# A change to a kernel

A Trainium2 kernel in raw Bass. Each change is traced through the code before it is run; then its result is given, and at the end why.

## The inputs

From the reference program:

~~~python
D_MODEL = 1024
BATCH = 1
SEQ = 256
DEPTH = 2
N_MIXERS = 2
N_ATTN_LAYERS = (DEPTH + 1) // 2
N_MLSTM_LAYERS = DEPTH // 2
DA_HEADS = 8
DA_HEAD_DIM = 64
DA_V_DIM = 2 * DA_HEAD_DIM
DA_PROJ = 3 * DA_HEADS * 2 * DA_HEAD_DIM
Q_BLOCK = 128
REL_BUCKETS = 32
REL_MAX_DIST = 128
ML_HEADS = 4
ML_V_DIM = D_MODEL // ML_HEADS
ML_QK_DIM = ML_V_DIM // 2
ML_CHUNK = 64
CONV_WIDTH = 4
ML_QK_WIDTH = 2 * ML_HEADS * ML_QK_DIM
ML_V_WIDTH = ML_HEADS * ML_V_DIM
ML_PROJ = ML_QK_WIDTH + 2 * ML_V_WIDTH + 2 * ML_HEADS
D_FF = 4 * D_MODEL
EPS = 1e-6
DEPTH_2 = 1
PLE_DIM = 256
RET_HEADS = 4
RET_QK_DIM = 256
RET_V_DIM = 512
RET_CHUNK = 128
MLA_HEADS = 8
MLA_NOPE_DIM = 128
MLA_ROPE_DIM = 64
MLA_QK_DIM = MLA_NOPE_DIM + MLA_ROPE_DIM
MLA_V_DIM = 128
MLA_Q_LORA = 384
MLA_KV_LORA = 256
ATTN_BLOCK = 128
D_FF_2 = 4 * D_MODEL
ROPE_BASE = 10000.0
RMS_EPS = 1e-6
RET_QK_W = RET_HEADS * RET_QK_DIM
RET_V_W = RET_HEADS * RET_V_DIM
MLA_V_W = MLA_HEADS * MLA_V_DIM
def setup_inputs(seed=0):
    out = dict(first_inputs(seed))
    for name, value in second_inputs(seed + 1).items():
        if name != "x":
            out[name + "_2"] = value
    return out
def setup_inputs(seed=0):
    import zlib
    import numpy as np
    out = dict(_drawn_inputs(seed))
    spreads = {}
    factors = {'mlstm_b_i': 64.0,
     'mlstm_conv_b': 8.0,
     'mlstm_head_norm': 2.814,
     'ret_norm_2': 10.796,
     'q_lat_norm_2': 8.0,
     'kv_lat_norm_2': 4.75,
     'q_norm_2': 8.0,
     'k_norm_2': 8.0,
     'norm_ple_2': 146.935,
     'norm_mlp_2': 3.539}
    for name, (base, spread) in spreads.items():
        noise = np.random.default_rng([zlib.crc32(name.encode()), seed]).standard_normal(out[name].shape)
        drawn = base * np.exp(spread * noise) if base else spread * noise
        out[name] = __import__('jax').numpy.asarray(drawn.astype(out[name].dtype))
    for name, factor in factors.items():
        out[name] = (out[name] * factor).astype(out[name].dtype)
    return out
~~~

## The kernel

This version passes the check below. Parts that the changes do not touch are left out, as marked.

~~~python
import math
from contextlib import ExitStack
import numpy as np
import concourse.bass as bass
from concourse import mybir
F32 = mybir.dt.float32
F32R = mybir.dt.float32r
BF16 = mybir.dt.bfloat16
I32 = mybir.dt.int32
ALU = mybir.AluOpType
ACT = mybir.ActivationFunctionType
AXIS = mybir.AxisListType.X
P = 128
S = 256
TT = S // P
D = 1024
DC = D // P
# ... lines 18 to 23 left out
AHEAD = 6
AHEAD_0 = AHEAD - 1
DA_H, DA_D = 8, 64
ML_H, ML_QK, ML_V = 4, 128, 256
CONV = 4
RET_H, RET_QK, RET_V = 4, 256, 512
MLA_H, NOPE, ROPE = 8, 128, 64
# ... lines 31 to 50 left out
def constants():
# ... lines 52 to 66 left out
    mask = np.concatenate([np.zeros((P, P)), causal, causal], axis=1)
# ... lines 68 to 72 left out
def schedule(w):
# ... lines 74 to 80 left out
    def chunks(name, first, last):
        g, c = groups[name], first
        while c < last:
            n = min(g["per"], last - c)
            src = g["weight"][g["rows"] + c * P:g["rows"] + (c + n) * P, g["col"]:g["col"] + g["ncols"]]
            g["units"].append((count[0], c, n))
            stream.append(("unit", count[0], src.rearrange("(c p) n -> p c n", p=P), n, g["ncols"]))
# ... lines 88 to 97 left out
    for name, col in (("q0", 0), ("k0", D), ("q1", HALF), ("k1", D + HALF), ("v0", 2 * D), ("v1", 2 * D + HALF)):
        group(name, qkv, col, HALF, "x0", DC, 2, 0)
# ... lines 100 to 124 left out
    for name, col in (("rq0", at[0]), ("rq1", at[0] + HALF), ("rk0", at[1]), ("rk1", at[1] + HALF)):
# ... lines 126 to 161 left out
def turns():
# ... lines 163 to 168 left out
    split("x0", pairs)
# ... lines 170 to 194 left out
    for name in ("rq0", "rq1", "rk0", "rk1"):
# ... lines 196 to 214 left out
    for i, (name, a, d) in enumerate(order):
# ... lines 216 to 227 left out
def build(nc, w, out):
    groups, group_list, stream, mlps = schedule(w)
    turn, turn_list = turns()
    total_units = stream[-1][1] + 1
    NX = 8
    with ExitStack() as ctx:
# ... lines 234 to 249 left out
        zeros = sb("zeros", [HALF], BF16)
# ... lines 251 to 391 left out
        turn_ps = ctx.enter_context(nc.psum_tensor("turn_ps", [P, 2, HALF], F32))
# ... lines 393 to 402 left out
        turn_act = sem("turn_act")
        turn_dve = sem("turn_dve")
# ... lines 405 to 424 left out
        zeros_ready = sem("zeros_ready")
# ... lines 426 to 520 left out
        def turn_bank(name):
            return (score if name in in_score else turn_ps)[:, turn[name]["index"] % 2, :]
        def wait_turn(eng, name):
            eng.wait_ge(turn_filled, turn[name]["index"] + 1)
        OPERAND = {"x0": (a_hi, a_lo, 0), "x2": (a_hi, a_lo, 0), "x5": (a_hi, a_lo, 0), "x7": (a_hi, a_lo, 0),
# ... lines 526 to 528 left out
        SPLIT = {"x0": (a_hi, a_lo, "attn_norm", 0), "x1": (a_hi, a_lo, "mlp_norm", 0),
# ... lines 530 to 535 left out
        def split_parts(name):
            base, c0 = name.split(".")
            hi, lo, g, at = SPLIT[base]
            c0 = int(c0)
            n = turn[name]["act_end"] - turn[name]["act"]
            for j in range(n):
                c = c0 + j
                scale = None if g is None else gain(g, 0 if at is None else at + c)
                yield turn_bank(name)[:, j * S:(j + 1) * S], hi[:, c, :], lo[:, c, :], scale
        TAIL = [(0, slice(0, HALF), group_ps("pg1")[:, 0, :]), (1, slice(0, S), group_ps("pg1")[:, 1, 0:S]),
                (1, slice(S, HALF), score[:, 0, 0:S])]
        def run_group(name, each, slots=None, part=slice(None)):
            for n, unit in list(enumerate(groups[name]["units"]))[part]:
# ... lines 549 to 558 left out
        def _(sp):
            def load_x(n):
                cols = slice(2 * n * P, 2 * (n + 1) * P)
                src = w["x"][0, :, cols].rearrange("(t p) n -> p t n", p=P)
                sp.dma_start(x[:, :, cols], src).then_inc(x_loaded[n], 16)
            load_x(0)
            def load(k, src, chunks, ncols, it=None):
# ... lines 566 to 569 left out
                sp.dma_start(dst, src).then_inc(landed[k % RING], 16)
# ... lines 571 to 575 left out
            def load_down(w2, k, i, it=None):
                for u in range(4):
                    at = i * HALF + u * P if it is None else it * HALF + (u * P - HALF)
                    src = w2[at:at + P, :] if it is None else w2[bass.ds(at, P), :]
                    load(k + u, src.rearrange("p (c n) -> p c n", c=1), 1, D, it)
# ... lines 581 to 586 left out
            for item in stream:
                if item[0] == "unit":
                    _, k, src, chunks, ncols = item
                    load(k, src, chunks, ncols)
# ... lines 591 to 602 left out
            for i, (tt, c0, c1) in enumerate(parts):
# ... lines 604 to 607 left out
        def _(pe):
            seen = {"source": 0}
            next_turn = [0]
            def product(o, hi, lo, whi, wlo, start, stop):
                pe.matmul(o, hi, whi, start=start, stop=False)
                pe.matmul(o, hi, wlo, start=False, stop=False)
                return pe.matmul(o, lo, whi, start=False, stop=stop)
            def wait_source(source, c):
# ... lines 616 to 619 left out
                value = turn[name]["dve"] + j + 1
                if value > seen["source"]:
                    pe.wait_ge(turn_dve, value)
                    seen["source"] = value
            def open_turn(name):
                assert turn[name]["index"] == next_turn[0], name
                next_turn[0] += 1
                if turn[name]["index"] >= 2:
                    before = turn_list[turn[name]["index"] - 2]
                    if before["act_end"] > before["act"]:
                        pe.wait_ge(turn_act, before["act_end"])
                    if before["dve_end"] > before["dve"]:
                        pe.wait_ge(turn_dve, before["dve_end"])
                return turn_bank(name)
            def transposed(name, sources, by=ident):
                bank = open_turn(name)
                for j, src in enumerate(sources):
                    last = pe.transpose(bank[:, j * P:(j + 1) * P], src, by)
# ... lines 638 to 648 left out
            def open_pair(name):
                i = groups[name]["index"]
                if i >= 2:
                    before = group_list[i - 2]
                    if before["act"]:
                        pe.wait_ge(group_act, before["act_end"])
                    if before["dve"]:
                        pe.wait_ge(group_dve, before["dve_end"])
                return group_ps(name)
            def dense(name, slots=None, part=slice(None)):
                g = groups[name]
                ps = group_ps(name) if part.start else open_pair(name)
                hi, lo, c_at = OPERAND[g["source"]]
                ncols, last_c = g["ncols"], g["units"][-1][1] + g["units"][-1][2] - 1
                def unit(u):
                    k, c0, n = u
                    wait_source(g["source"], c0 + n - 1)
                    if name == "q0":
                        parts = [(c0 + j, tt, slice(tt * P, (tt + 1) * P), slice(j * HALF, (j + 1) * HALF))
                                 for j in range(n) for tt in range(TT)]
                        for c, tt, rows, cols in parts:
                            if k == 0 and c == tt == 0:
                                pe.wait_ge(hi_half, 1)
                            elif tt == 0 and c == max(c0, 1):
                                pe.wait_ge(hi_ready, k + 1)
                            pe.matmul(ps[:, tt, :], hi[:, c, rows], w_hi[:, k, cols], start=c == 0, stop=False)
                            pe.matmul(ps[:, tt, :], lo[:, c, rows], w_hi[:, k, cols], start=False, stop=False)
                        pe.wait_ge(lo_ready, k + 1)
                        for c, tt, rows, cols in parts:
                            last = pe.matmul(ps[:, tt, :], hi[:, c, rows], w_lo[:, k, cols], start=False,
                                             stop=c == last_c)
                        last.then_inc(unit_used, 1)
                        return
                    pe.wait_ge(lo_ready, k + 1)
                    for tt in range(TT):
                        for j in range(n):
                            c = c0 + j
                            cols = slice(j * ncols, (j + 1) * ncols)
                            rows = slice(tt * P, (tt + 1) * P)
                            last = product(ps[:, tt, 0:ncols], hi[:, c_at + c, rows], lo[:, c_at + c, rows],
                                           w_hi[:, k % RING, cols], w_lo[:, k % RING, cols], c == 0, c == last_c)
                    last.then_inc(unit_used, 1)
                run_group(name, unit, slots, part)
# ... lines 692 to 784 left out
            def warm(n):
                for _ in range(n):
                    pe.matmul(score[:, 0, :], zeros[:, 0:P], zeros[:, :], start=True, stop=True)
            pe.wait_ge(zeros_ready, 1)
# ... lines 789 to 816 left out
            def da_score(h):
# ... lines 818 to 822 left out
                pe.wait_ge(turn_act, turn["k0b" if h < 4 else "k1b"]["act_end"])
# ... lines 824 to 831 left out
            def values(h0):
                bank = open_turn(f"av{h0}").rearrange("p (t h d) -> p t h d", t=TT, h=2)
                for h in (h0, h0 + 1):
                    pe.wait_ge(turn_act, turn[f"ap{h}"]["act_end"])
# ... lines 836 to 868 left out
            def spread(n):
                pe.wait_ge(turn_act, turn[f"gT{n}"]["act_end"])
# ... lines 871 to 944 left out
            def ret_turn(name, half):
                pe.wait_ge(ret_roped, ("rq0", "rq1", "rk0", "rk1").index(name) + 1)
                transposed(f"{name}{'ab'[half]}", [work[:, 1, tt, (2 * half + j) * P:(2 * half + j + 1) * P]
                                                   for j in range(2) for tt in range(TT)])
            def ret_score(h):
                if h >= 2:
                    pe.wait_ge(ret_decayed, h - 1)
                pe.wait_ge(turn_dve, turn["rk1b"]["dve_end"])
# ... lines 953 to 968 left out
            def mla_turn(which, part, b):
                tile, ready = (lq_sb, lq_ready) if which == "mq" else (kv, lk_ready)
                pe.wait_ge(ready, 1 if (which, part) == ("mk", "n") else 2)
                if part == "n":
                    src = [tile[:, tt, 2 * b + j, 0:NOPE] for j in range(2) for tt in range(TT)]
                else:
                    src = [rot[:, tt, 4 * b + 2 * j:4 * b + 2 * j + 2, :] for j in range(2) for tt in range(TT)]
                transposed(f"{which}{part}{b}", src)
            def mla_score(h):
# ... lines 978 to 981 left out
                pe.wait_ge(turn_act, turn["mkn3"]["act_end"])
                pe.wait_ge(turn_dve, turn["mkr1"]["dve_end"])
# ... lines 984 to 993 left out
            def mla_value(h):
                bank = open_turn(f"lv{h}")
                pe.wait_ge(turn_act, turn[f"lp{h}"]["act_end"])
# ... lines 997 to 1013 left out
            dense("rk1", {2: lambda: ret_turn("rk0", 0), 3: lambda: ret_turn("rk0", 1)})
            dense("uq0")
            dense("uq1", {1: lambda: ret_turn("rk1", 0)})
            dense("uq2", {1: lambda: ret_turn("rk1", 1)})
# ... lines 1018 to 1079 left out
        def _(act):
# ... lines 1081 to 1084 left out
            def square_sum(src, total, cols, done, value):
# ... lines 1086 to 1088 left out
                act.activation(junk[:, cols], src, ACT.Square, accum_out=total).then_inc(done, 1)
# ... lines 1090 to 1101 left out
            def split_turn(name):
                wait_turn(act, name)
                for src, hi, _, scale in split_parts(name):
                    if scale is None:
                        act.activation(hi, src, ACT.Copy).then_inc(turn_act, 1)
                    else:
                        act.activation(hi, src, ACT.Copy, scale=scale).then_inc(turn_act, 1)
# ... lines 1109 to 1120 left out
            def dense(name, slots=None, part=slice(None), ahead=AHEAD):
                run_group(name, lambda u: split_until(u[0] + ahead), slots, part)
            def empty(name, outs, func=ACT.Copy, scales=None):
                wait_group(act, name)
                for tt in range(TT):
# ... lines 1126 to 1129 left out
                    else:
                        act.activation(outs[tt], ps, func, scale=scales[tt]).then_inc(group_act, 1)
            def row_norm(v):
                return [rstd[:, v, tt:tt + 1] for tt in range(TT)]
            def mlp(m, meanwhile=None):
# ... lines 1135 to 1138 left out
                def step(k, h, it=None, hi=h_hi):
# ... lines 1140 to 1149 left out
                    for i in range(2):
                        act.wait_ge(hid_ready, at(h + i + 1, it, TT))
                        act.activation(hi[:, 2 * i:2 * i + 2, :], hid[:, 2 * i:2 * i + 2, :], ACT.Copy)\
# ... lines 1153 to 1163 left out
                step(k0 + 4 + RING * (steps - 2), h0 + TT * (steps - 1), hi=e_hi)
# ... lines 1165 to 1168 left out
            act.activation(gains[:, 0:DC], turn_bank("gains0")[:, 0:DC], ACT.Copy).then_inc(turn_act, 1)
            act.wait_ge(turn_act, 1)
            split_turn("x0.0")
# ... lines 1172 to 1175 left out
            split_turn("x0.2")
            split_until(1)
            split_turn("x0.4")
            split_turn("x0.6")
            def setup_slot():
                wait_turn(act, "gains")
                act.activation(gains[:, DC:], turn_bank("gains")[:, DC:P], ACT.Copy).then_inc(turn_act, 1)
                act.wait_ge(turn_act, turn["gains"]["act_end"])
# ... lines 1184 to 1188 left out
            def da_exp(h):
                act.wait_ge(da_maxed, h + 1)
                b = h % 2
                for j, cols in enumerate((WIDE, TALL)):
# ... lines 1193 to 1197 left out
            def da_probs(h):
                wait_turn(act, f"ap{h}")
                act.activation(da_pt[:, h % 2, :], turn_bank(f"ap{h}")[:, 0:SCORE], ACT.Copy).then_inc(turn_act, 1)
            def values(h0):
                name = f"av{h0}"
                wait_turn(act, name)
                for i in range(2 * TT):
                    tt, h = i // 2, i % 2
                    square_sum(turn_bank(name)[:, i * P:(i + 1) * P], da_ss[:, h0 // 2, tt, h:h + 1], slice(0, P),
                               turn_act, turn[name]["act"] + i + 1)
            empty_qk = lambda name, n: empty(name, [qk_sb[:, n, tt, :] for tt in range(TT)], scales=row_norm(0))
            def copy_heads(name, dst, h0):
                for half in range(2):
                    turn_name = f"{name}{'ab'[half]}"
                    wait_turn(act, turn_name)
                    act.activation(dst[:, h0 + 2 * half:h0 + 2 * half + 2, :],
                                   turn_bank(turn_name).rearrange("p (h s) -> p h s", h=2), ACT.Copy)\
                        .then_inc(turn_act, 1)
# ... lines 1216 to 1248 left out
            dense("mq", {2: lambda: x_squares(2)}, slice(1, 3), AHEAD_0)
# ... lines 1250 to 1252 left out
            def gate_log():
                act.wait_ge(ml_abs, 1)
                mark(act.activation(g_exp, g_abs, ACT.Exp, scale=-1.0))
                own()
                act.activation(g_ln, g_exp, ACT.Ln, bias=1.0).then_inc(ml_ln, 1)
            def weights():
                act.wait_ge(ml_args, 2)
                for h in range(ML_H):
# ... lines 1261 to 1263 left out
                    act.activation(ml_w[:, h, P:S], spread[:, P:S], ACT.Exp, bias=g0, scale=-1.0)
                    act.activation(ml_w[:, h, TALL], ml_w[:, h, TALL], ACT.Exp, bias=g1).then_inc(ml_wexp, 1)
                act.activation(g_em, g_nm, ACT.Exp, scale=-1.0).then_inc(ml_em, 1)
            def convolve(b):
                wait_turn(act, f"conv{b}")
                for j in range(2):
                    c = 2 * b + j
                    act.activation(ml_t[:, c, :], turn_bank(f"conv{b}")[:, j * S:(j + 1) * S], ACT.Identity,
                                   scale=gain("mlstm_conv_w", (CONV - 1) * DC + c), bias=gain("mlstm_conv_b", c))\
                        .then_inc(turn_act, 1)
            def silu(b):
                act.wait_ge(turn_dve, turn[f"conv{b}"]["dve_end"])
                two = ml_t[:, 2 * b:2 * b + 2, :]
                act.activation(two, two, ACT.Silu).then_inc(ml_silu, 1)
            def ml_square(h):
                for tt in range(TT):
                    name = f"mv{h}.{tt}"
                    wait_turn(act, name)
                    act.activation(ml_n[:, tt, h, :], turn_bank(name)[:, 0:ML_V + 1], ACT.Copy).then_inc(turn_act, 1)
                    square_sum(turn_bank(name)[:, 0:ML_V], r_ss[:, tt, h:h + 1], slice(0, ML_V), turn_act,
                               turn[name]["act_end"])
# ... lines 1285 to 1287 left out
            def rows_copy(n):
# ... lines 1289 to 1292 left out
                act.activation(g_rows[0:2 * ML_H, :], turn_bank(f"gT{n}")[0:2 * ML_H, 0:S], ACT.Copy)\
                    .then_inc(turn_act, 1)
# ... lines 1295 to 1327 left out
            def lat_squares():
                act.wait_ge(group_act, groups["ckv"]["act_end"])
                for tt in range(TT):
                    for n, cols in enumerate((slice(0, Q_LORA), slice(Q_LORA, LAT))):
                        square_sum(lat_sb[:, tt, cols], lat_ss[:, n, tt:tt + 1], cols, lat_sq, 2 * tt + n + 1)
            def empty_rope(name):
                n = ("rq0", "rq1", "rk0", "rk1").index(name)
# ... lines 1335 to 1337 left out
            def mla_copy(which, b):
# ... lines 1339 to 1341 left out
                act.activation(dst, turn_bank(name).rearrange("p (h s) -> p h s", h=2), ACT.Copy,
                               scale=gain("q_norm_2" if which == "mq" else "k_norm_2", 0)).then_inc(turn_act, 1)
# ... lines 1344 to 1349 left out
            def mla_exp(h):
                act.wait_ge(l_maxed, h + 1)
                b = h % 2
                for j, cols in enumerate((WIDE, TALL)):
# ... lines 1354 to 1356 left out
            def mla_probs(h):
                wait_turn(act, f"lp{h}")
                act.activation(l_pt[:, h % 2, :], turn_bank(f"lp{h}")[:, 0:SCORE], ACT.Copy).then_inc(turn_act, 1)
            def mla_value(h):
                wait_turn(act, f"lv{h}")
                act.activation(lo_t[:, h, :], turn_bank(f"lv{h}")[:, 0:S], ACT.Copy).then_inc(turn_act, 1)
# ... lines 1363 to 1376 left out
            dense("rk1")
            empty_rope("rk1")
# ... lines 1379 to 1432 left out
            def split_mo(n):
                wait_group(act, "gr1")
                act.wait_ge(turn_act, turn["lv7"]["act_end"])
# ... lines 1436 to 1465 left out
            for i, (tt, cols, src) in enumerate(TAIL):
                act.wait_ge(tail_done, i + 1)
                act.activation(gate[:, tt, HALF + cols.start:HALF + cols.stop], src,
                               ACT.Sigmoid, scale=rstd[:, 7, tt:tt + 1]).then_inc(group_act, 1)
        @block.vector
        def _(dve):
# ... lines 1472 to 1474 left out
            def split_unit(k, it=None):
                dve.wait_ge(hi_ready, k + 1 if it is None else it * RING + (k + 1))
                n = sizes.get(k, UNIT) if it is None else UNIT
                dve.tensor_tensor(w_lo[:, k % RING, 0:n], raw[:, k % RING, 0:n], w_hi[:, k % RING, 0:n],
                                  ALU.subtract).then_inc(lo_ready, 1)
# ... lines 1480 to 1483 left out
            def dense(name, slots=None, part=slice(None), ahead=AHEAD):
                run_group(name, lambda u: split_until(u[0] + ahead), slots, part)
            def split_turn(name):
                dve.wait_ge(turn_act, turn[name]["act_end"])
                for src, hi, lo, scale in split_parts(name):
                    if scale is None:
                        dve.tensor_tensor(lo, src, hi, ALU.subtract).then_inc(turn_dve, 1)
                    else:
                        dve.scalar_tensor_tensor(lo, src, scale, hi.bitcast(F32), ALU.mult, ALU.subtract)\
                            .then_inc(turn_dve, 1)
            def copy_turn(name, dst, src):
                if turn[name]["act_end"] > turn[name]["act"]:
                    dve.wait_ge(turn_act, turn[name]["act_end"])
                else:
                    wait_turn(dve, name)
                dve.tensor_copy(dst, src).then_inc(turn_dve, 1)
# ... lines 1500 to 1503 left out
            def mlp(m, v, meanwhile=None):
# ... lines 1505 to 1508 left out
                def step(k, h, it=None, hi=h_hi, lo=h_lo):
# ... lines 1510 to 1521 left out
                    for i in range(2):
                        dve.wait_ge(hid_hi, at(h + i + 1, it, TT))
                        rows = slice(2 * i, 2 * i + 2)
                        dve.tensor_tensor(lo[:, rows, :], hid[:, rows, :], hi[:, rows, :], ALU.subtract)\
                            .then_inc(hid_lo, 1)
                def step_tail(k, it=None):
                    for u in range(2, 4):
                        split_unit(k + 12 + u, it)
                split_until(k0 + 7)
                if meanwhile:
                    meanwhile()
                step(k0, h0)
                invert(v)
                with dve.Fori(1, steps - 1) as i:
                    step(k0 - 4, h0, i)
                    step_tail(k0 - 4, i)
                step(k0 + 4 + RING * (steps - 2), h0 + TT * (steps - 1), hi=e_hi, lo=e_lo)
                split_to[0] = k0 + 8 * steps
                split_until(k0 + 8 * steps + 2)
                dve.wait_ge(inv_ready, m + 1)
            def mlp_out(m, v, n):
                if n == 0:
                    dve.wait_ge(down_half, m + 1)
                else:
                    dve.wait_ge(unit_used, mlps[m] + 8 * (FF // HALF))
                cols = slice(n * HALF, (n + 1) * HALF)
                for tt in range(TT):
                    dve.scalar_tensor_tensor(x[:, tt, cols], down[n][:, tt, :], inv_ms[:, v, tt:tt + 1],
                                             x[:, tt, cols], ALU.mult, ALU.add).then_inc(x_ready, 1)
            def mlp_end(m, v, turns_of):
                for n in range(2):
                    mlp_out(m, v, n)
                    if n == 0:
                        split_turn(f"{turns_of}.0")
                        split_turn(f"{turns_of}.2")
            def add_to_x(name, n):
                wait_group(dve, name)
                cols = slice(n * HALF, (n + 1) * HALF)
                for tt in range(TT):
                    dve.tensor_tensor(x[:, tt, cols], x[:, tt, cols], group_ps(name)[:, tt, :], ALU.add)\
                        .then_inc(x_ready, 1)
            def rotate(o1, o2, t1, t2, x1, x2, cos, sin):
                mark(dve.tensor_tensor(o1, x1, cos, ALU.mult))
                n = mark(dve.tensor_tensor(t1, x2, sin, ALU.mult))
                mark(dve.tensor_tensor(o2, x2, cos, ALU.mult))
                mark(dve.tensor_tensor(t2, x1, sin, ALU.mult))
                own(n)
                mark(dve.tensor_tensor(o1, o1, t1, ALU.subtract))
                own()
# ... lines 1571 to 1577 stand in the diff
            dve.tensor_tensor(w_lo[:, 0, HALF:], raw[:, 0, HALF:], w_hi[:, 0, HALF:], ALU.subtract)\
                .then_inc(lo_ready, 1)
            split_to[0] = 1
            split_turn("x0.2")
            split_until(1)
            split_turn("x0.4")
            split_turn("x0.6")
            def bias_slot():
                dve.wait_ge(bias_psum, 1)
                dve.tensor_copy(bias_rows[0:DA_H, :], score[0:DA_H, 0, 0:3 * P - 1]).then_inc(bias_rows_ready, 1)
            def lambda_sums():
                dve.wait_ge(lam_loaded, 64)
                mark(dve.tensor_tensor(lam_prod[0:1, :, :], lam_in[0:1, 0::2, :], lam_in[0:1, 1::2, :], ALU.mult))
                own()
                dve.tensor_reduce(lam_s[0:1, :], lam_prod[0:1, :, :], AXIS, ALU.add).then_inc(lam_sum, 1)
            def setup_slot():
                dve.wait_ge(fgain_t_loaded, 16)
                dve.wait_ge(turn_act, turn["gains"]["act_end"])
                two_norms = gains[:, GAIN["norm_mix_2"]:GAIN["norm_mix_2"] + DC]
                mark(dve.tensor_tensor(two_norms, two_norms, fgain_t[:, :], ALU.mult))
                dve.wait_ge(lam_exp, 1)
                mark(dve.scalar_tensor_tensor(neg_lam[:, :], lam_e[:, 1:2], LAMBDA_INIT, lam_e[:, 0:1],
                                              ALU.subtract, ALU.subtract))
            k_flat = turns_k[:, :, :, :].rearrange("p a t n -> p (a t n)")
            a_flat = ang[:, :, :, :].rearrange("p a t n -> p (a t n)")
            def angles():
                dve.wait_ge(pos_loaded, 32)
                mark(dve.tensor_copy(pos_f[:, :], pos_i[:, :]))
                own()
                for a in range(2):
                    for tt in range(TT):
                        mark(dve.tensor_scalar(ang[:, a, tt, :], inv[:, :], pos_f[:, tt:tt + 1], None, ALU.mult))
                own()
                for a in range(2):
                    mark(dve.tensor_scalar(turns_k[:, a, :, :], ang[:, a, :, :], 1 / TWO_PI, 0.25 * a,
                                           ALU.mult, ALU.add))
                for step in (ROUND, -ROUND):
                    own()
                    mark(dve.tensor_scalar(turns_k[:, :, :, :], turns_k[:, :, :, :], step, None, ALU.add))
            def reduced_angles():
                for part in (PI_A, PI_B, PI_C):
                    own()
                    mark(dve.scalar_tensor_tensor(a_flat, k_flat, -part, a_flat, ALU.mult, ALU.add))
                own()
                mark(dve.tensor_scalar(ang[:, 1, :, :], ang[:, 1, :, :], TWO_PI / 4, None, ALU.add))
                own()
                dve.tensor_scalar(a_flat, a_flat, PI_SAFE, -PI_SAFE, ALU.min, ALU.max).then_inc(angles_ready, 1)
            def da_logits(h):
                dve.wait_ge(da_scored, h + 1)
# ... lines 1627 to 1632 left out
            def da_maxima(h):
                dve.wait_ge(da_biased, h + 1)
                b = h % 2
                for j, cols in enumerate((WIDE, TALL)):
# ... lines 1637 to 1645 left out
            def da_mix(h):
                own()
                b = h % 2
                scaled = [mark(dve.tensor_scalar(da_e[:, b, 1, cols], da_e[:, b, 1, cols], da_nl[:, b, j:j + 1], None,
                                                 ALU.mult)) for j, cols in enumerate((WIDE, TALL))]
                for j, cols in enumerate((WIDE, TALL)):
# ... lines 1652 to 1670 left out
            def da_scale(h):
                dve.wait_ge(da_norm, h // 2 + 1)
                dve.wait_ge(turn_dve, turn[f"av{h}"]["dve_end"])
# ... lines 1674 to 1695 left out
            def ml_gates():
# ... lines 1697 to 1703 left out
                last.then_inc(turn_dve, 1)
                dve.wait_ge(turn_dve, turn["gateT"]["dve_end"])
# ... lines 1706 to 1708 left out
            def ml_log_forget():
                dve.wait_ge(ml_ln, 1)
                last = None
                for tt in range(TT):
                    last = dve.scalar_tensor_tensor(g_lf[:, tt, :], g_fz[:, tt, :], 0.0, g_ln[:, tt, :],
                                                    ALU.min, ALU.subtract)
                last.then_inc(ml_lf, 1)
            def split_columns(values):
                mark(dve.tensor_copy(g_split[:, :, 0:ML_H], values))
                own()
                dve.tensor_tensor(g_split[:, :, ML_H:], values, g_split[:, :, 0:ML_H], ALU.subtract).then_inc(ml_split, 1)
            def ml_cumulated():
# ... lines 1721 to 1723 left out
                mark(dve.tensor_tensor(g_g, g_i, g_F, ALU.subtract))
# ... lines 1725 to 1743 left out
            def ml_arguments():
                dve.wait_ge(ml_spread, 2)
                for src, dst in ((slice(0, P), slice(0, P)), (slice(P, S), TALL)):
                    dve.tensor_tensor(ml_w[:, :, dst], spread_to(causal_t, 1, [ML_H, P]), spread[:, :, src],
                                      ALU.subtract).then_inc(ml_args, 1)
            def convolve(b):
                name = f"conv{b}"
                dve.wait_ge(turn_act, turn[name]["act_end"])
                done = [0, 0]
                for shift in range(1, CONV):
                    for j in range(2):
                        c = 2 * b + j
                        tap = gain("mlstm_conv_w", (CONV - 1 - shift) * DC + c)
                        src = turn_bank(name)[:, j * S:(j + 1) * S - shift]
# ... lines 1758 to 1760 left out
                        ins = dve.scalar_tensor_tensor(dst, src, tap, dst, ALU.mult, ALU.add)
                        if shift == CONV - 1 and j == 1:
                            ins.then_inc(turn_dve, 1)
# ... lines 1764 to 1770 left out
            def ml_denominators(half):
                two = slice(2 * half, 2 * half + 2)
                dve.wait_ge(turn_act, turn[f"mv{2 * half + 1}.1"]["act_end"])
# ... lines 1774 to 1796 left out
            dense("mq", None, slice(1, 3), AHEAD_0)
# ... lines 1798 to 1822 left out
            def x4_squares(tt):
                dve.wait_ge(gained_ready, 4)
                dve.tensor_tensor_reduce(out=flat_q[:, tt * D:(tt + 1) * D], in0=x[:, tt, :], in1=x[:, tt, :], scale=1.0, scalar=0.0, op0=ALU.mult,
# ... lines 1826 to 1840 left out
            def ret_rotate(name):
                n = ("rq0", "rq1", "rk0", "rk1").index(name)
                dve.wait_ge(group_act, groups[name]["act_end"])
                if n:
                    wait_turn(dve, ("rq0", "rq1", "rk0")[n - 1] + "b")
                    dve.wait_ge(ret_roped, n)
                src, dst = (work[:, i, :, :].rearrange("p t (h d) -> p t h d", h=2) for i in range(2))
                tmp = [l_work[:, i * HALF:(i + 1) * HALF].rearrange("p (t h d) -> p t h d", t=TT, h=2)
                       for i in range(2)]
                cos, sin = (spread_to(trig[:, i, :, 0:P], 2, [TT, 2, P]) for i in (1, 0))
                rotate(dst[:, :, :, 0:P], dst[:, :, :, P:], tmp[0], tmp[1], src[:, :, :, 0:P], src[:, :, :, P:],
                       cos, sin).then_inc(ret_roped, 1)
            def ret_copy(name, half):
                n = ("rq0", "rq1", "rk0", "rk1").index(name)
                turn_name = f"{name}{'ab'[half]}"
                c = 4 * (n % 2) + 2 * half
                copy_turn(turn_name, (rq_t if n < 2 else rk_t)[:, c:c + 2, :],
                          turn_bank(turn_name).rearrange("p (c s) -> p c s", c=2))
# ... lines 1859 to 1908 left out
            def mla_k():
                dve.wait_ge(l_norm, 2)
                for tt in range(TT):
                    k = kv[:, tt, :, 0:NOPE]
                    last = dve.tensor_tensor(k, k, spread_to(lk_r[:, tt, :], 2, [MLA_H, NOPE]), ALU.mult)
                last.then_inc(lk_ready, 1)
            def mla_k_rot():
                wait_turn(dve, "mqr1")
                for tt in range(TT):
                    last = dve.tensor_tensor(rot[:, tt, :, :], spread_to(kr_sb[:, 3, tt, :], 1, [MLA_H, ROPE]),
                                             spread_to(lk_r[:, tt, :], 2, [MLA_H, ROPE]), ALU.mult)
                last.then_inc(lk_ready, 1)
            def mla_rot_copy(which, b):
                name = f"{which}r{b}"
                bank = turn_bank(name).rearrange("p (h s) -> p h s", h=2)
                if which == "mq":
                    copy_turn(name, lq_t[:, 2 * b:2 * b + 2, :], bank)
                else:
                    wait_turn(dve, name)
                    dve.wait_ge(lk_zeroed, 1)
                    dve.tensor_copy(lk_t[0:ROPE, 4 * b:4 * b + 4:2, :], bank[0:ROPE, :, :])
                    dve.tensor_copy(lk_t[ROPE:P, 4 * b + 1:4 * b + 4:2, :], bank[ROPE:P, :, :]).then_inc(turn_dve, 1)
            def mla_logits(h):
                dve.wait_ge(l_scored, h + 1)
                b = h % 2
                if h >= 3:
                    wait_turn(dve, f"lp{h - 3}")
                dve.tensor_tensor(l_e[:, h % 3, :], score[:, b, 0:SCORE], mask[:, :], ALU.add).then_inc(l_masked, 1)
                dve.wait_ge(l_masked, h + 1)
                for j, cols in enumerate((WIDE, TALL)):
                    last = dve.tensor_reduce(l_nm[:, b, j:j + 1], l_e[:, h % 3, cols], AXIS, ALU.max, negate=True)
                last.then_inc(l_maxed, 1)
            def mla_recip(h):
                dve.wait_ge(l_exped, h + 1)
                b = h % 2
                dve.reciprocal(l_rec[:, b, :], l_sum[:, b, :]).then_inc(l_reced, 1)
                dve.wait_ge(l_reced, h + 1)
                for j, cols in enumerate((WIDE, TALL)):
                    last = dve.tensor_scalar(l_e[:, h % 3, cols], l_e[:, h % 3, cols], l_rec[:, b, j:j + 1], None, ALU.mult)
                last.then_inc(l_scaled, 1)
            def mla_slot(n):
                if n < MLA_H:
                    mla_logits(n)
                if 1 <= n <= MLA_H:
                    mla_recip(n - 1)
            dense("cq", {1: lambda: (split_turn("x5.4"), split_turn("x5.6"), x4_squares(0), x4_squares(1))}, first)
            dense("ckv", None, first)
            dense("cq", None, second)
            dense("ckv", {2: lambda: (normed(0), normed(1)), 3: lambda: (normed(2), normed(3))}, second)
# ... lines 1958 to 1966 stand in the diff
                dense(f"ukv{n}")
                ret_decay(n)
            dense("rv0", {0: mla_sums_q, 3: mla_sums_k})
            dense("rv1", {0: lambda: mla_q(0), 1: lambda: mla_q(1), 2: mla_k})
            ret_value(0)
            dense("rv2", {n: (lambda n=n: mla_rot_copy("mq", n - 2)) for n in (2, 3)})
            mla_k_rot()
            ret_value(1)
            dense("rv3")
            ret_value(2)
            dense("rg0", {n: (lambda n=n: mla_rot_copy("mk", n)) for n in range(2)})
            ret_value(3)
            dense("rg1", {n: (lambda n=n: mla_slot(n)) for n in range(4)})
            dense("rg2", {n: (lambda n=n: mla_slot(4 + n)) for n in range(4)})
            dense("rg3", {0: lambda: mla_slot(8), 2: lambda: gate_out(0), 3: lambda: gate_out(1)})
            dense("gm0", {0: lambda: (split_turn("roT.0"), gate_out(2)), 1: lambda: (split_turn("roT.2"), gate_out(3)),
                          2: lambda: split_turn("roT.4"), 3: lambda: split_turn("roT.6")})
            dense("gm1", {n: (lambda n=n: split_turn(f"roT.{8 + 2 * n}")) for n in range(4)})
            dense("gr0")
            dense("gr1")
            def mix_ret(n):
                wait_group(dve, f"br{n}")
                dve.wait_ge(mo_lo, 4)
                dve.wait_ge(group_act, groups["gr1"]["act_end"])
                cols = slice(n * HALF, (n + 1) * HALF)
                for tt in range(TT):
                    dve.tensor_tensor(mix[:, tt, cols], group_ps(f"br{n}")[:, tt, :], gr[:, tt, cols], ALU.mult)\
                        .then_inc(group_dve, 1)
            def mix_mla(n):
                wait_group(dve, f"bm{n}")
                cols = slice(n * HALF, (n + 1) * HALF)
                for tt in range(TT):
                    dve.tensor_tensor(gm[:, tt, cols], group_ps(f"bm{n}")[:, tt, :], gm[:, tt, cols], ALU.mult)\
                        .then_inc(group_dve, 1)
                for tt in range(TT):
                    dve.wait_ge(group_dve, groups[f"bm{n}"]["dve_end"] - 1 + tt)
                    dve.tensor_tensor(mix[:, tt, cols], mix[:, tt, cols], gm[:, tt, cols], ALU.add)\
                        .then_inc(mixed, 1)
            def split_mo(n):
                dve.wait_ge(mo_hi, n + 1)
                two = slice(2 * n, 2 * n + 2)
                dve.tensor_tensor(a_lo[:, two, :], lo_t[:, two, :], a_hi[:, two, :], ALU.subtract).then_inc(mo_lo, 1)
            dense("br0", {2 * n + 1: (lambda n=n: split_mo(n)) for n in range(4)})
            mix_ret(0)
            dense("br1")
            mix_ret(1)
            dense("bm0", {1: lambda: split_turn("pT.0")})
            mix_mla(0)
            dense("bm1", {2: lambda: split_turn("mixT.0"), 3: lambda: split_turn("mixT.2")})
            mix_mla(1)
            dense("wo0", {1: lambda: (split_turn("mixT.4"), split_turn("mixT.6"))}, first)
            dense("wo1", None, slice(0, 1))
            dense("wo0", None, second)
            add_to_x("wo0", 0)
            dense("wo1", {2: lambda: (split_turn("x6.0"), split_turn("x6.2"))}, slice(1, 4))
            add_to_x("wo1", 1)
            split_turn("x6.4")
            split_turn("x6.6")
            mlp(2, 6)
            mlp_end(2, 6, "x7")
            dense("pl0", ahead=AHEAD // 2)
            dense("pl1", ahead=AHEAD // 2 + 1)
            for n in range(2):
                if n == 0:
                    dense("pg0", {0: lambda: (split_turn("x7.4"), split_turn("x7.6"))}, slice(0, 1), AHEAD // 2)
                    dense("pg0", None, slice(1, 4))
                else:
                    dense("pg1")
                parts = [(tt, slice(0, HALF)) for tt in range(TT)] if n == 0 else [part[:2] for part in TAIL]
                for i, (tt, cols) in enumerate(parts):
                    dve.wait_ge(group_act, groups[f"pg{n}"]["act_end"] - len(parts) + i + 1)
                    cols = slice(n * HALF + cols.start, n * HALF + cols.stop)
                    mark(dve.tensor_tensor(gate[:, tt, cols], gate[:, tt, cols], ple[:, tt, cols], ALU.mult))
                    own()
                    dve.tensor_tensor(gate[:, tt, cols], gate[:, tt, cols], x[:, tt, cols], ALU.add)\
                        .then_inc(out_ready, 1)
        @block.gpsimd
        def _(pool):
            mark, own = own_order(pool, pool_step)
            def factor(dst, means, sums, scale, eps, done):
                mark(pool.tensor_scalar(means, sums, scale, eps, ALU.mult, ALU.add))
                own()
                shape = dst.shape[1:]
                half = mhalf[:, 0:math.prod(shape)]
                if len(shape) == 2:
                    half = half.rearrange("p (a b) -> p a b", a=shape[0])
                pool.tensor_tensor(dst, means, half, ALU.pow).then_inc(done, 1)
# ... lines 2054 to 2063 stand in the diff
            own()
            pool.memset(mhalf[:, :], -0.5).then_inc(set_ready, 1)
            pool.wait_ge(landed[2], 16)
            for i, name in enumerate(("attn_lambda_q1", "attn_lambda_k1", "attn_lambda_q2", "attn_lambda_k2")):
                pool.dma_start(lam_in[0:1, i, :], w[name]).then_inc(lam_loaded, 16)
            pool.dma_start(inv[:, :], w["c_inv"][0, :].partition_broadcast(P)).then_inc(pos_loaded, 16)
            with nc.allow_non_contiguous_dma(reason="256 positions"):
                pool.dma_start(pos_i[:, :], w["positions_2"][0, :].rearrange("(t p) -> p t", p=P))\
                    .then_inc(pos_loaded, 16)
            with nc.allow_non_contiguous_dma(reason="8 values a partition"):
                pool.dma_start(fgain_t[:, :], w["final_norm"].rearrange("(c p) -> p c", p=P))\
                    .then_inc(fgain_t_loaded, 16)
            pool.wait_ge(set_ready, 1)
            x_factor(0)
            pool.wait_ge(bias_rows_ready, 1)
            pool.dma_start(bias_dram[:, 0:3 * P - 1], bias_rows[0:DA_H, :]).then_inc(bias_stored, 16)
            pool.wait_ge(bias_stored, 16)
            skewed = bass.AP(bias_dram.tensor, 0, [[1, P], [SCORE, DA_H], [1, 2 * P]])
            pool.dma_start(bias[:, :, WIDE], skewed).then_inc(bias_loaded, 16)
            pool.memset(lk_t[:, :, :], 0.0).then_inc(lk_zeroed, 1)
            for n in range(DA_H // 2):
                pool.wait_ge(turn_act, turn[f"av{2 * n}"]["act_end"])
                keep = (1.0 - LAMBDA_INIT) ** -2
                factor(da_r[:, n, :, :], da_ms[:, n, :, :], da_ss[:, n, :, :], keep / P, keep * EPS, da_norm)
            x_factor(1)
            pool.memset(g_rows[:, :].bitcast(F32), 0.0)
            mark(pool.tensor_tensor(pick_cols[:, :], ident[:, 0:ML_H], ident[:, ML_H:2 * ML_H], ALU.add))
            own()
            pool.tensor_copy(pick[:, :, :], pick_cols[:, :].unsqueeze(2).to_broadcast([P, ML_H, P]))\
                .then_inc(pick_ready, 1)
            pool.wait_ge(x_ready, x_version(2))
            pool.dma_start(gate_b[:, 0:ML_H], w["mlstm_b_i"][0, :].partition_broadcast(P)).then_inc(ml_loaded, 16)
            pool.dma_start(gate_b[:, ML_H:], w["mlstm_b_f"][0, :].partition_broadcast(P)).then_inc(ml_loaded, 16)
            pool.memset(ml_v[:, :, :, ML_V:], 1.0).then_inc(ml_ones, 1)
            x_factor(2)
            for half in range(2):
                two = slice(2 * half, 2 * half + 2)
                pool.wait_ge(ml_ms, half + 1)
                factor(r_r[:, :, two], r_t[:, :, two], r_ms[:, :, two], 1 / ML_V, EPS, ml_norm)
            pool.wait_ge(x_ready, x_version(3))
            pool.dma_start(final_gain[:, :], w["final_norm"].partition_broadcast(P)).then_inc(fgain_loaded, 16)
            x_factor(3)
            pool.wait_ge(fgain_loaded, 16)
            for n in range(2):
                cols = slice(n * HALF, (n + 1) * HALF)
                for tt in range(TT):
                    pool.wait_ge(x_ready, x_version(4, 2 * n + tt + 1))
                    if 2 * n + tt:
                        pool.wait_ge(gained_ready, 2 * n + tt)
                    pool.tensor_tensor(gained[:, tt, cols], x[:, tt, cols], final_gain[:, cols], ALU.mult)\
# ... lines 2114 to 2153 left out
            pool.wait_ge(turn_filled, turn["roT.14"]["index"] + 1)
# ... lines 2155 to 2180 left out
~~~

## The check

Each version is built for the chip and then run in the instruction-level simulator with its race detector on. The run must end, and the outputs must be finite and agree with the reference within bounds. A version can fail by a data race, a semaphore race, a deadlock, NaN or inf, wrong values, a read of memory that it has not written, or a refusal by the build. The simulator fills memory that was never written with NaN and refuses most reads of bytes that still belong to an earlier tile.

## Change 1, to the kernel above

~~~diff
--- before.py
+++ after.py
@@ -1571,7 +1571,10 @@
                 return dve.tensor_tensor(o2, o2, t2, ALU.add)
             def spread_to(ap, axis, shape):
                 return ap.unsqueeze(axis).to_broadcast([P, *shape])
-            split_turn("x0.0")
+            dve.memset(zeros[:, :], 0.0).then_inc(zeros_ready, 1)
+            for j, (src, hi, lo, scale) in enumerate(split_parts("x0.0")):
+                dve.wait_ge(turn_act, turn["x0.0"]["act"] + j + 1)
+                dve.scalar_tensor_tensor(lo, src, scale, hi.bitcast(F32), ALU.mult, ALU.subtract).then_inc(turn_dve, 1)
             dve.wait_ge(hi_half, 1)
             dve.tensor_tensor(w_lo[:, 0, 0:HALF], raw[:, 0, 0:HALF], w_hi[:, 0, 0:HALF], ALU.subtract)
             dve.wait_ge(hi_ready, 1)
@@ -1958,9 +1961,11 @@
             dense("rq0", {0: shared_key, 1: lambda: split_turn("lat.0"), 2: lambda: split_turn("lat.2"),
                           3: lambda: split_turn("lat.4")})
             for name, before in (("rq1", "rq0"), ("rk0", "rq1"), ("rk1", "rk0")):
-                dense(name, {0: lambda before=before: ret_rotate(before), 2: lambda before=before: ret_copy(before, 0),
-                             3: lambda before=before: ret_copy(before, 1)})
-            dense("uq0", {0: lambda: ret_rotate("rk1")})
+                dense(name, {0: lambda before=before: ret_rotate(before)}, slice(0, 1), AHEAD_0)
+                dense(name, {2: lambda before=before: ret_copy(before, 0), 3: lambda before=before: ret_copy(before, 1)},
+                      slice(1, 4))
+            dense("uq0", {0: lambda: ret_rotate("rk1")}, slice(0, 1), AHEAD_0)
+            dense("uq0", None, slice(1, None))
             dense("uq1", {1: lambda: ret_copy("rk1", 0)})
             dense("uq2", {1: lambda: ret_copy("rk1", 1)})
             for n in range(4):
@@ -2054,10 +2059,8 @@
             def x_factor(v):
                 pool.wait_ge(x_squared, TT * (v + 1 - (v > 4)))
                 factor(rstd[:, v, :], msx[:, v, :], ssx[:, v, :], 1 / D, EPS, rstd_ready)
-            pool.memset(zeros[:, :], 0.0).then_inc(zeros_ready, 1)
             pool.dma_start(onehot[0:BUCKETS + 1, :], w["c_onehot"]).then_inc(small_loaded, 16)
             pool.dma_start(table[0:BUCKETS, :], w["rel_bias"]).then_inc(small_loaded, 16)
-            pool.wait_ge(zeros_ready, 1)
             mark(pool.memset(table[BUCKETS:BUCKETS + 1, :], NEG))
             own()
             mark(pool.memset(ones_row[0:1, :], 1.0))
~~~

### Trace

1. The diff, in order.
 - DVE prologue: adds `dve.memset(zeros[:, :], 0.0).then_inc(zeros_ready, 1)`.
 - DVE prologue: `split_turn("x0.0")` becomes a loop waiting on `turn_act` at `act + j + 1` per part. It touches a `turn_ps` bank, `a_hi`, `a_lo` and `turn_dve`.
 - DVE middle: `rq1`, `rk0`, `rk1` are cut into `slice(0, 1)` with `AHEAD_0` and `slice(1, 4)` with the default. `uq0` is cut into `slice(0, 1)` and `slice(1, None)`.
 - Pool: removes the memset of `zeros` and the `pool.wait_ge(zeros_ready, 1)`.

2. Does `zeros` still have one writer before its reader? The DVE memset raises `zeros_ready` to 1, and the Pool increment is gone, so the total stays 1. PE runs `pe.wait_ge(zeros_ready, 1)` before its later matmuls; `warm` reads `zeros[:, 0:P]` and `zeros[:, :]`. `zeros` is a bf16 SBUF tensor 512 wide, legal for a VectorE memset. The DVE waits on nothing printed before it, so PE cannot starve. The increment is attached to the producing instruction. Closed.

3. What did the removed Pool wait protect? The next Pool instruction writes `table[BUCKETS:BUCKETS + 1, :]`, row 32. The DMA before it writes `table[0:BUCKETS, :]`, rows 0 to 31, which are disjoint. Neither touches `zeros`. The following instructions keep `mark` and `own()` on `pool_step`, and `set_ready` is signalled by the `mhalf` memset after two `own()` calls. No printed Pool line reads `zeros`. Closed.

4. Does the cut `dense` lose a slot? `run_group` does `list(enumerate(groups[name]["units"]))[part]`, so n stays the global index. For `rq1`, trip n=0 runs with key 0; trips 1, 2, 3 run with keys 2 and 3. `ret_rotate(before)` and both `ret_copy` calls still occur once, in the old order, given four units. These groups have DC = 8 chunks. The line for `rq1` is left out, but `slice(1, 4)` agrees with four units and with the keys 2 and 3.

5. Can a smaller lookahead on unit 0 close a cycle? With first unit u, DVE now calls `split_until(u + 5)` before `ret_rotate`, where it called `split_until(u + 6)`. `ret_rotate("rq0")` waits for ACT to empty `rq0`, whose last unit is u-1, and that is already split. `ret_rotate("rq1")`, inside `rk0`, also waits for turn `rq0b`. By the pattern of `dense("rk1", {2: ret_turn("rk0", 0), 3: ...})`, PE fills it within `rq1`, whose units are also split. Trip n=1 then calls `split_until(u + 7)` and catches up. Nothing awaited by DVE needs the lo half of unit u+6. For `uq0`, `slice(1, None)` takes every remaining unit, even if there are none; the next `dense` raises the bound. Closed.

6. The values of the new prologue loop. ACT first copies `gains0` and raises `turn_act` to 1. `split_turn("x0.0")` then issues two ACTIVATEs for the parts j=0 and j=1, so `act` = 1 and `act_end` = 3. DVE waits for 2 at j=0 and for 3 at j=1. Part j=0 reads `hi[:, 0, :]`, which the ACTIVATE that raised 2 has written; part j=1 is alike. `SPLIT["x0"]` names `attn_norm`, so `scale` is never None, and the gains column was written before count 1. `turn_act` is raised by ACT alone in every printed line, so the counts are unambiguous. PE's `wait_source` uses `dve + j + 1`, and each part still increments once. SBUF data and semaphores hold.

7. Which PSUM bank do the two engines use in that loop? `turn_ps` is `[P, 2, HALF]` float32, so one index holds 512 × 4 = 2048 bytes, exactly one bank. `split_parts` yields `turn_bank(name)[:, j * S:(j + 1) * S]`: part 0 is columns 0 to 255 and part 1 is columns 256 to 511 of the same bank, on all 128 partitions.

8. Is ACT out of that bank when DVE enters? ACT issues j=0, then j=1 with no wait between them. Completion of j=0 raises `turn_act` to 2 and releases DVE's j=0 read of columns 0 to 255. ACT's j=1 read of columns 256 to 511 is then running or about to run. DVE's wait for 3 comes only after its j=0 instruction, so nothing orders DVE j=0 against ACT j=1. The old line `dve.wait_ge(turn_act, turn[name]["act_end"])` waited for 3 and kept DVE out until ACT had left.

9. Do disjoint columns or two reads excuse it? The Trainium skill's page on PSUM says any two different engines in one bank and 32-partition quadrant at once raise a collision, ScalarE read with VectorE read included, even at disjoint columns, and readers mostly get wrong data. The surrounding code fits that: `copy_turn` waits for `act_end` whenever ACT also uses the turn, as for `av{h}`, where ACT's squares feed nothing into the copy. Against ACT, that wait has no data reason, only the bank.

10. Remaining neighbours: `x0.2`, `x0.4` and `x0.6` still use `split_turn` with the full wait. PE reuses the bank only after `act_end` and `dve_end`. The DVE memset ahead of the loop shares no bytes with it.

11. Forecast: the Pool and lookahead hunks close. The fault that stands is the unordered use of one `turn_ps` bank by DVE part 0 and ACT part 1 of `x0.0`, at the very start. It would be met as a PSUM bank conflict. The residual doubt is whether the race detector counts two reads of disjoint columns; the data order itself is sound.

Verdict before the run: it fails with a data race (chance of passing: 42 in 100).

### Result

The version failed with a data race.

~~~text
PsumBankConflict: PSUM bank conflict (core 0): DVE READ(turn_ps) and the earlier Activation READ(turn_ps) both use PSUM bank 5, partitions 0-31, and nothing orders them: the earlier instruction is Activation instruction #5 and engine DVE is only synchronized with Activation instructions through #4.
Prior Instruction I-5512 : ACT Activation out=[dt.float32r@a_both_set+512:[[4096, 128], [1, 256]]] in=[dt.float32@turn_ps_set+768:[[1024, 128], [1, 256]], 0, dt.float32@gains_set+1:[[128, 128], [1, 1]], 0] func=ActivationFunctionType.Copy  update:S[turn_act]++1
Current Instruction I-7124 : DVE TensorScalarPtr wait:S[turn_act]>=2 out=[dt.float32r@a_both_set+256:[[4096, 128], [1, 256]]] in=[dt.float32@turn_ps_set+512:[[1024, 128], [1, 256]], dt.float32@gains_set:[[128, 128], [1, 1]], dt.float32@a_both_set:[[4096, 128], [1, 256]]] op0=AluOpType.mult reverse0=False op1=AluOpType.subtract reverse1=False apply_transpose=False is_tensor_scalar_addr=False is_scalar_tensor_tensor=True is_tensor_tensor_scan=False negate_second_output=False  update:S[turn_dve]++1
~~~

## Trying a fix

Step 8 found it: DVE's part 0 of `x0.0`, released by `turn_act` >= 2, reads `turn_ps` bank 5 while ACT instruction #5, part 1 at offset 768, may still read it. DVE is synchronized only through #4. Waiting for `act_end`, 3, before the loop supplies the missing order.

~~~diff
--- before.py
+++ after.py
@@ -1573,7 +1573,5 @@
                 return ap.unsqueeze(axis).to_broadcast([P, *shape])
             dve.memset(zeros[:, :], 0.0).then_inc(zeros_ready, 1)
-            for j, (src, hi, lo, scale) in enumerate(split_parts("x0.0")):
-                dve.wait_ge(turn_act, turn["x0.0"]["act"] + j + 1)
-                dve.scalar_tensor_tensor(lo, src, scale, hi.bitcast(F32), ALU.mult, ALU.subtract).then_inc(turn_dve, 1)
+            split_turn("x0.0")
             dve.wait_ge(hi_half, 1)
             dve.tensor_tensor(w_lo[:, 0, 0:HALF], raw[:, 0, 0:HALF], w_hi[:, 0, 0:HALF], ALU.subtract)
~~~

`split_turn("x0.0")` waits for `turn_act` at `act_end` before either DVE part, so ACT has left the bank, and it issues the same two instructions with the same `turn_dve` counts. The `zeros` memset on DVE and the cut lookaheads stay. The remaining risk is a second fault behind the first: the Pool order after its lost wait, or the `AHEAD_0` cuts, which rest partly on left-out lines. Steps 2 to 5 close both, so a pass is likely. Chance of passing: 86 in 100.

The patched version passed the check.

The run confirms that with the full wait this version passes, with the `zeros` memset on DVE, the Pool wait gone and the `AHEAD_0` cuts kept; the patched version was not run on a chip. The patch cures the fault. It gives up the per-part waits, and with them the overlap of DVE part 0 with ACT part 1.

## Why change 1 failed

The rule comes from the message and from the Trainium skill's page on PSUM: two different engines may not use one bank and 32-partition quadrant at once, two reads of disjoint columns included. Before the change, the wait for `act_end` in `split_turn` kept DVE out until both of ACT's reads had completed.

That page measured ScalarE reads against VectorE reads as raising the error and mostly returning wrong data, so a chip would be at risk of both whenever the reads overlap in time.

The trace in hindsight. The forecast before the first run leaned the right way, and steps 7 to 9 decided it. The run settles the doubt in step 11: the detector does count two reads of disjoint columns in one bank.

Step 4's four units per group rest on left-out lines, and so do step 5's order of units in the stream and its placing of `split_until` before the slot calls. So does step 9's remark about `av{h}`, since no printed line calls `copy_turn` for it. The patched version keeps the cut `dense` calls with `AHEAD_0`, the DVE memset and the removed Pool wait, and its pass supports steps 2 to 5 in the simulator.

To carry over. When a wait for an engine's last access to a PSUM bank is split into per-part waits, check whether the parts share a bank and quadrant; correct data order for each part does not keep the two engines' accesses apart.
